# Causal convolution divided between engines: the last two channel chunks go to ScalarE products and GpSimd adds, and the order of the modulation tiles in the last head pair is rearranged to match

A Trainium2 kernel in raw Bass, reviewed for correctness before it was run.

## The reference

~~~python
import math
import jax, jax.numpy as jnp
from jax import lax
import numpy as np
D_MODEL = 2048
BATCH = 1
SEQ = 256
DEPTH = 1
ATTN_WIDTH = D_MODEL // 2
CONV_WIDTH = D_MODEL - ATTN_WIDTH
D_MIX = ATTN_WIDTH + CONV_WIDTH
DIFF_HEAD_DIM = 64
N_DIFF_HEADS = ATTN_WIDTH // (2 * DIFF_HEAD_DIM)
CONV_KERNEL = 31
Q_BLOCK = 128
PEER_HEADS = 8
PEER_KEYS = 128
N_EXPERTS = PEER_KEYS * PEER_KEYS
PEER_TOPK = 16
PEER_KEY_DIM = 256
PEER_TOK_BLOCK = 64
EPS = 1e-6
IN_COLS = 3 * ATTN_WIDTH + 2 * CONV_WIDTH
kernel_name = "hybrid_diffattn_conformer_peer_block"
def rms_norm(x, g):
    xf = x.astype(jnp.float32)
    y = xf * lax.rsqrt(jnp.mean(xf * xf, axis=-1, keepdims=True) + EPS)
    return (y * g.astype(jnp.float32)).astype(x.dtype)
def layer_norm(x, g, b):
    xf = x.astype(jnp.float32)
    mu = jnp.mean(xf, axis=-1, keepdims=True)
    var = jnp.mean(jnp.square(xf - mu), axis=-1, keepdims=True)
    y = (xf - mu) * lax.rsqrt(var + EPS)
    return (y * g.astype(jnp.float32) + b.astype(jnp.float32)).astype(x.dtype)
def lambda_init_fn(layer_idx):
    return 0.8 - 0.6 * math.exp(-0.3 * layer_idx)
def alibi_slopes(n_heads):
    return 2.0 ** (-8.0 * (np.arange(n_heads, dtype=np.float32) + 1.0) / n_heads)
def diff_attention(qkv, lq1, lk1, lq2, lk2, g_subln, lambda_init):
    B, S, _ = qkv.shape
    H, Dh = N_DIFF_HEADS, DIFF_HEAD_DIM
    q, k, v = jnp.split(qkv, 3, axis=-1)
    q = q.reshape(B, S, H, 2, Dh).transpose(0, 2, 3, 1, 4)
    k = k.reshape(B, S, H, 2, Dh).transpose(0, 2, 3, 1, 4)
    v = v.reshape(B, S, H, 2 * Dh).transpose(0, 2, 1, 3)
    lam = (jnp.exp(jnp.sum(lq1.astype(jnp.float32) * lk1.astype(jnp.float32)))
           - jnp.exp(jnp.sum(lq2.astype(jnp.float32) * lk2.astype(jnp.float32)))
           + lambda_init)
    slopes = jnp.asarray(alibi_slopes(H))
    scale = 1.0 / math.sqrt(Dh)
    n_blocks = S // Q_BLOCK
    q_blocks = jnp.moveaxis(q.reshape(B, H, 2, n_blocks, Q_BLOCK, Dh), 3, 0)
    starts = jnp.arange(n_blocks, dtype=jnp.int32) * Q_BLOCK
    k_pos = jnp.arange(S, dtype=jnp.int32)
    def block_fn(args):
        qb, start = args
        q_pos = start + jnp.arange(Q_BLOCK, dtype=jnp.int32)
        s = jnp.einsum('bhmqd,bhmkd->bhmqk', qb, k).astype(jnp.float32) * scale
        dist = (q_pos[:, None] - k_pos[None, :])
        bias = -slopes[:, None, None, None] * dist.astype(jnp.float32)
        s = jnp.where(dist >= 0, s + bias, -jnp.inf)
        p = jax.nn.softmax(s, axis=-1)
        a = p[:, :, 0] - lam * p[:, :, 1]
        return jnp.einsum('bhqk,bhkd->bhqd', a.astype(v.dtype), v)
    o = lax.map(block_fn, (q_blocks, starts))
    o = o.transpose(1, 0, 3, 2, 4).reshape(B, S, H, 2 * Dh)
    o = rms_norm(o, g_subln) * (1.0 - lambda_init)
    return o.reshape(B, S, ATTN_WIDTH)
def conformer_conv(glu_in, conv_w, conv_b, ln_g, ln_b):
    a, gate = jnp.split(glu_in, 2, axis=-1)
    u = a * jax.nn.sigmoid(gate)
    y = lax.conv_general_dilated(
        u, conv_w[:, None, :].astype(u.dtype), window_strides=(1,),
        padding=[(CONV_KERNEL - 1, 0)],
        dimension_numbers=('NWC', 'WIO', 'NWC'),
        feature_group_count=CONV_WIDTH)
    y = y + conv_b
    y = layer_norm(y, ln_g, ln_b)
    return jax.nn.silu(y)
def peer_ffn(h, w_q, k1, k2, u_tab, v_tab):
    B, S, D = h.shape
    T = B * S
    half = PEER_KEY_DIM // 2
    q = (h @ w_q).reshape(T, PEER_HEADS, PEER_KEY_DIM)
    hf = h.reshape(T, D)
    nb = T // PEER_TOK_BLOCK
    q_b = q.reshape(nb, PEER_TOK_BLOCK, PEER_HEADS, PEER_KEY_DIM)
    h_b = hf.reshape(nb, PEER_TOK_BLOCK, D)
    def block_fn(args):
        hb, qb = args
        s1 = jnp.einsum('thd,kd->thk', qb[..., :half], k1)
        s2 = jnp.einsum('thd,kd->thk', qb[..., half:], k2)
        v1, i1 = lax.top_k(s1, PEER_TOPK)
        v2, i2 = lax.top_k(s2, PEER_TOPK)
        cand = (v1[..., :, None] + v2[..., None, :]).reshape(
            PEER_TOK_BLOCK, PEER_HEADS, PEER_TOPK * PEER_TOPK)
        cand_idx = (i1[..., :, None] * PEER_KEYS + i2[..., None, :]).reshape(
            PEER_TOK_BLOCK, PEER_HEADS, PEER_TOPK * PEER_TOPK)
        top, pos = lax.top_k(cand, PEER_TOPK)
        idx = jnp.take_along_axis(cand_idx, pos, axis=-1)
        g = jax.nn.softmax(top.astype(jnp.float32), axis=-1)
        u = u_tab[idx]
        vv = v_tab[idx]
        act = jax.nn.gelu(jnp.einsum('thkd,td->thk', u, hb).astype(jnp.float32),
                          approximate=False) * g
        return jnp.einsum('thk,thkd->td', act.astype(vv.dtype), vv)
    out = lax.map(block_fn, (h_b, q_b))
    return out.reshape(B, S, D)
def setup_inputs(seed: int = 0) -> dict:
    key = jax.random.key(seed)
    ks = jax.random.split(key, 24)
    D = D_MODEL
    f32 = jnp.float32
    nrm = lambda k, shape, s: jax.random.normal(k, shape, f32) * s
    gain = lambda k, shape: 1.0 + nrm(k, shape, 0.05)
    return {
        "x": nrm(ks[0], (BATCH, SEQ, D), 1.0),
        "c": nrm(ks[1], (BATCH, D), 1.0),
        "w_ada": nrm(ks[2], (DEPTH, D, 6 * D), 0.2 * D ** -0.5),
        "b_ada": nrm(ks[3], (DEPTH, 6 * D), 0.01),
        "g_pre_mix": gain(ks[4], (DEPTH, D)),
        "g_post_mix": gain(ks[5], (DEPTH, D)),
        "g_pre_ffn": gain(ks[6], (DEPTH, D)),
        "g_post_ffn": gain(ks[7], (DEPTH, D)),
        "w_in": nrm(ks[8], (DEPTH, D, IN_COLS), D ** -0.5),
        "lambda_q1": nrm(ks[9], (DEPTH, DIFF_HEAD_DIM), 0.1),
        "lambda_k1": nrm(ks[10], (DEPTH, DIFF_HEAD_DIM), 0.1),
        "lambda_q2": nrm(ks[11], (DEPTH, DIFF_HEAD_DIM), 0.1),
        "lambda_k2": nrm(ks[12], (DEPTH, DIFF_HEAD_DIM), 0.1),
        "g_subln": gain(ks[13], (DEPTH, 2 * DIFF_HEAD_DIM)),
        "conv_w": nrm(ks[14], (DEPTH, CONV_KERNEL, CONV_WIDTH), CONV_KERNEL ** -0.5),
        "conv_b": nrm(ks[15], (DEPTH, CONV_WIDTH), 0.01),
        "conv_ln_g": gain(ks[16], (DEPTH, CONV_WIDTH)),
        "conv_ln_b": nrm(ks[17], (DEPTH, CONV_WIDTH), 0.01),
        "w_out": nrm(ks[18], (DEPTH, D_MIX, D), D_MIX ** -0.5),
        "peer_wq": nrm(ks[19], (DEPTH, D, PEER_HEADS * PEER_KEY_DIM), D ** -0.5),
        "peer_k1": nrm(ks[20], (DEPTH, PEER_KEYS, PEER_KEY_DIM // 2), (PEER_KEY_DIM // 2) ** -0.5),
        "peer_k2": nrm(ks[21], (DEPTH, PEER_KEYS, PEER_KEY_DIM // 2), (PEER_KEY_DIM // 2) ** -0.5),
        "peer_u": nrm(ks[22], (DEPTH, N_EXPERTS, D), D ** -0.5),
        "peer_v": nrm(ks[23], (DEPTH, N_EXPERTS, D), (PEER_HEADS * PEER_TOPK) ** -0.5),
    }
def reference(x, c, w_ada, b_ada, g_pre_mix, g_post_mix, g_pre_ffn, g_post_ffn,
              w_in, lambda_q1, lambda_k1, lambda_q2, lambda_k2, g_subln,
              conv_w, conv_b, conv_ln_g, conv_ln_b, w_out,
              peer_wq, peer_k1, peer_k2, peer_u, peer_v):
    for l in range(DEPTH):
        lambda_init = lambda_init_fn(l)
        mod = jax.nn.silu(c) @ w_ada[l] + b_ada[l]
        sh_m, sc_m, gt_m, sh_f, sc_f, gt_f = [m[:, None, :] for m in jnp.split(mod, 6, axis=-1)]
        h = rms_norm(x, g_pre_mix[l]) * (1.0 + sc_m) + sh_m
        proj = h @ w_in[l]
        qkv = proj[..., :3 * ATTN_WIDTH]
        glu_in = proj[..., 3 * ATTN_WIDTH:]
        y_attn = diff_attention(qkv, lambda_q1[l], lambda_k1[l], lambda_q2[l], lambda_k2[l],
                                g_subln[l], lambda_init)
        y_conv = conformer_conv(glu_in, conv_w[l], conv_b[l], conv_ln_g[l], conv_ln_b[l])
        mix = jnp.concatenate([y_attn, y_conv], axis=-1) @ w_out[l]
        x = x + gt_m * rms_norm(mix, g_post_mix[l])
        h = rms_norm(x, g_pre_ffn[l]) * (1.0 + sc_f) + sh_f
        ff = peer_ffn(h, peer_wq[l], peer_k1[l], peer_k2[l], peer_u[l], peer_v[l])
        x = x + gt_f * rms_norm(ff, g_post_ffn[l])
    return x
_drawn_inputs = setup_inputs
def setup_inputs(seed=0):
    import zlib
    import numpy as np
    out = dict(_drawn_inputs(seed))
    spreads = {}
    factors = {'g_pre_mix': 3.672,
     'g_post_mix': 4.355,
     'g_post_ffn': 8.0,
     'lambda_q1': 8.0,
     'lambda_k1': 8.0,
     'lambda_k2': 31.777,
     'g_subln': 5.113,
     'conv_b': 8.0,
     'conv_ln_g': 5.733,
     'conv_ln_b': 8.0,
     'lambda_q2': 2.778}
    for name, (base, spread) in spreads.items():
        noise = np.random.default_rng([zlib.crc32(name.encode()), seed]).standard_normal(out[name].shape)
        drawn = base * np.exp(spread * noise) if base else spread * noise
        out[name] = __import__('jax').numpy.asarray(drawn.astype(out[name].dtype))
    for name, factor in factors.items():
        out[name] = (out[name] * factor).astype(out[name].dtype)
    return out
~~~

## The kernel before

This version passed the check below.

Parts that the change does not touch are left out, as marked.

~~~python
from contextlib import ExitStack
import math
import concourse.bass as bass
from concourse import mybir
P = 128
D = 2048
T = 256
TD = 192
TS = T - TD
SLICES = P // TS
KC = D // P
HEADS = 8
HEAD_DIM = 64
TAPS = 31
PAD = TAPS - 1
CONV_CHUNKS = 8
PEER_HEADS = 8
KEYS = 128
TOPK = 16
EPS = 1e-6
LAMBDA_INIT = 0.8 - 0.6 * math.exp(-0.3 * 0)
SCALE = 1.0 / math.sqrt(HEAD_DIM)
SLOPES = [2.0 ** (-8.0 * (h + 1.0) / HEADS) for h in range(HEADS)]
FAR = 1e30
LOWEST = -3e38
RING = 8
UNIT = 1024
UCH = UNIT // P
BLOCKS = D // P
PAIRS = HEADS // 2
QK_BLOCKS = 4
SLOTS = 4
EXPERT_BLOCKS = KEYS
def at(i, step, first):
    return first if i is None else i * step + first
class Phase:
    def __init__(self, before, n, per, plain=()):
# ... lines 38 to 40 left out
        self.block, self.blocks = self.s // 2, per // 2
        self.splits = per - len(plain)
        self.h = before.h_end if before else 0
        self.h_end = self.h + n * self.splits
        assert self.splits % 2 == 0
    def nth(self, j):
        return self.h + sum(k not in self.plain for k in range(j))
    def count(self, j, i, back=0):
        return at(i, self.splits, self.nth(j) + 1 - back)
PH_WQ = Phase(None, BLOCKS // 4, 8)
PH_UP = Phase(PH_WQ, EXPERT_BLOCKS // 32, 16)
PH_MID = Phase(PH_UP, EXPERT_BLOCKS // 32, 16, plain=(1, 3, 7, 9, 11, 15))
PH_ROUTE = Phase(PH_MID, EXPERT_BLOCKS // 16, 16)
PH_DOWN = Phase(PH_ROUTE, EXPERT_BLOCKS // 8, 16)
N_A, N_W = 5 * KC, 2 * KC + 6 * PAIRS
W_QKV, W_OUT = KC, KC + 6 * PAIRS
A_GATE, A_FFN = 2 * KC, 3 * KC
MOD_ORDER = list(range(A_GATE))
for p in range(PAIRS):
    MOD_ORDER += [A_GATE + 4 * p, A_GATE + 4 * p + 1] + [A_FFN + p] * (p > 0)
    MOD_ORDER += [A_GATE + 4 * p + 2] + [A_FFN + p] * (p == 0) + [A_GATE + 4 * p + 3]
MOD_GATES = len(MOD_ORDER)
MOD_ORDER += range(A_FFN + PAIRS, N_A)
MOD_AT = {nth: n for n, nth in enumerate(MOD_ORDER)}
GATE_AT = [7, 7] + [min(2 * g + 8, g + 22) for g in range(2, KC)]
MIX_FIRST, MIX_SECOND = (0, 1, 4, 5), (2, 3, 6, 7)
B_UP = PH_UP.block
B_END = B_UP + EXPERT_BLOCKS
GROUPS = EXPERT_BLOCKS // 4
TOKEN_GROUPS = TD // 4
ROWS = PEER_HEADS * TOPK // SLICES
USE_FIRST, MASK_FIRST, PUT_FIRST = (5, 7, 9, 11, 13, 15), (4, 6, 8, 10, 12, 14), (7, 9, 11, 13, 15, 15)
USE, MASK, PUT = (1, 4, 6, 9, 12, 14), (0, 3, 5, 8, 11, 13), (3, 6, 8, 11, 14, 15)
DOTS_MID_FIRST, DOTS_MID = tuple(range(8, 16)), (1, 2, 5, 6, 9, 10, 13, 14)
DOTS_ROUTE_FIRST = DOTS_ROUTE = (0, 1, 3, 4, 5, 6, 8, 9, 11, 12, 13, 14)
N_MID_FIRST, N_MID, N_ROUTE_FIRST, N_ROUTE = (len(h) // 2 for h in (DOTS_MID_FIRST, DOTS_MID, DOTS_ROUTE_FIRST,
                                                                   DOTS_ROUTE))
ROW_MID = N_MID_FIRST
ROW_ROUTE_FIRST = ROW_MID + N_MID * (PH_MID.n - 1)
ROW_ROUTE = ROW_ROUTE_FIRST + N_ROUTE_FIRST
assert ROW_ROUTE + N_ROUTE * (PH_ROUTE.n - 1) == ROWS and N_MID_FIRST % 2 == N_MID % 2 == N_ROUTE_FIRST % 2 == N_ROUTE % 2 == 0
SUMS_FIRST, SUMS_AT = (6, 8, 9, 10, 12, 13, 14, 15), (0, 2, 4, 6, 8, 10, 12, 14)
# ... lines 83 to 85 left out
ALU = mybir.AluOpType
ACT = mybir.ActivationFunctionType
AXX = mybir.AxisListType.X
def build_block(nc, x, c, c_row, w_ada, w_gate_f, b_cols, g_cols, rows, w_front, lambdas, g_subln, conv_w,
                conv_vecs, peer_wq, peer_keys, peer_u, u_rows, peer_v, out):
    with ExitStack() as ctx:
        def sb(name, shape, dt=F32):
            return ctx.enter_context(nc.sbuf_tensor(name, shape, dt))
        def sem(name):
            return ctx.enter_context(nc.semaphore(name))
# ... lines 96 to 99 left out
        def region(start, *shape):
            n = int(math.prod(shape))
            v = big[:, start:start + n]
            if len(shape) == 2:
                v = v.rearrange("p (a b) -> p a b", b=shape[1])
            if len(shape) == 3:
                v = v.rearrange("p (a b c) -> p a b c", b=shape[1], c=shape[2])
            return v
# ... lines 108 to 112 left out
        qT = region(8192, KC, T)
        upad = region(10240, CONV_CHUNKS, T + PAD)
        mix_junk = region(10240, D)
        convT = region(12528, CONV_CHUNKS, T)
        sig = region(14576, CONV_CHUNKS, T)
        conv_sq = region(14576, CONV_CHUNKS, T)
        yT = region(16624, HEADS, T)
        qk = region(18672, 2 * QK_BLOCKS, T)
        v_tok = region(20720, 2, 2, T)
        acc_last = region(18672, D)
        gate_in_ring = region(20736, 2, D)
        probs = region(21744, 2, 2, 384)
        aT = region(23280, 2, 384)
        distm = region(24048, 384)
        o_n = region(24432, 2, T)
        conv_wt = region(24944, CONV_CHUNKS, TAPS)
        conv_v = region(25192, 3, CONV_CHUNKS)
        lam_in = region(25216, 4, HEAD_DIM)
        stat = region(25472, 2, T)
        gate_row = region(25984, D)
        g_row = region(28032, D)
        keysT = region(30080, 2, KEYS)
        diag = region(30464, 2, P)
        ff_tok = region(18432, 2, D)
        squares = region(8192, 8, 512)
        s_all = region(12288, 16, 2 * KEYS)
        rt = 0
        h_twice = region(8192, KC, P)
        h_tok = region(28672, D)
        acc = region(28672, D)
        f_second = region(12288, D)
        gate_f = region(4096, D)
        st = region(rt, 2, KEYS)
        st2 = region(rt + 256, 2, KEYS)
        cand = region(rt + 512, TOPK, TOPK)
        cand2 = region(rt + 768, TOPK * TOPK)
        picks = region(rt + 1024, 2, TOPK, TOPK)
# ... lines 150 to 161 left out
        with nc.sbuf_tensor("raw", [P, RING, UNIT], F32) as raw:
            pass
        w_low = sb("w_low", [P, RING, UNIT], F32R)
        with nc.sbuf_tensor("early", [P, 5 * D], F32) as early:
# ... lines 166 to 207 left out
        ps = ctx.enter_context(nc.psum_tensor("ps", [P, 8, 512], F32))
        x_saved = nc.dram_tensor("x_saved", (P, 2 * D), F32, kind="Internal").ap()
        gate_saved = nc.dram_tensor("gate_saved", (1, D), F32, kind="Internal").ap()
        gel_saved = nc.dram_tensor("gel_saved", (GROUPS, P, 4 * TD), F32, kind="Internal").ap()
        landed = [sem(f"landed{j}") for j in range(RING // 2)]
        mod_first = [sem(f"mod_first{j}") for j in range(SLOTS)]
        mod_in = [sem(f"mod_in{j}") for j in range(SLOTS)]
        w_in = [sem(f"w_in{j}") for j in range(SLOTS)]
        mod_used, w_used = sem("mod_used"), sem("w_used")
        c_in, x_in, small_in, bias_in, last_bias_in = (sem("c_in"), sem("x_in"), sem("small_in"), sem("bias_in"),
                                                       sem("last_bias_in"))
        late_in, g_row_in = sem("late_in"), sem("g_row_in")
        hi_ready, lo_ready, split_used, ada_used = (sem("hi_ready"), sem("lo_ready"), sem("split_used"),
                                                    sem("ada_used"))
        gemm_evac = sem("gemm_evac")
        consts, pool = sem("consts"), sem("pool")
        vec, s_first = sem("vec"), sem("s_first")
        silu_c = sem("silu_c")
        x_sq, x_var, x_root, x_diag, xn_ready = (sem("x_sq"), sem("x_var"), sem("x_root"), sem("x_diag"),
                                                 sem("xn_ready"))
        xn_put = sem("xn_put")
        mod_made, h_made_first = sem("mod_made"), sem("h_made_first")
        glu_done, sig_ready, glu_ready, tap = sem("glu_done"), sem("sig_ready"), sem("glu_ready"), sem("tap")
        qk_evac, v_evac = sem("qk_evac"), sem("v_evac")
        s_ready, s_read, neg_max, exp_done = sem("s_ready"), sem("s_read"), sem("neg_max"), sem("exp_done")
        a_ready, aT_ready, aT_copied = sem("a_ready"), sem("aT_ready"), sem("aT_copied")
        o_ready, o_ss, o_var, o_root, o_rcp = sem("o_ready"), sem("o_ss"), sem("o_var"), sem("o_root"), sem("o_rcp")
        on_ready, oT_ready, y_ready = sem("on_ready"), sem("oT_ready"), sem("y_ready")
        lam_dots, lam_e = sem("lam_dots"), sem("lam_e")
        chan_sum = sem("chan_sum")
        ln_sum, ln_mean, ln_cent, ln_sq, ln_var, ln_root, ln_n, z_ready = (
            sem("ln_sum"), sem("ln_mean"), sem("ln_cent"), sem("ln_sq"), sem("ln_var"), sem("ln_root"),
            sem("ln_n"), sem("z_ready"))
        gate_sum_ready, gate_made = sem("gate_sum_ready"), sem("gate_made")
        mix_first = sem("mix_first")
        mix_sq, mix_gated, m_var, m_root = sem("mix_sq"), sem("mix_gated"), sem("m_var"), sem("m_root")
        x2_ready, x2_sq, x2_var, x2_root, x2_diag = (sem("x2_ready"), sem("x2_sq"), sem("x2_var"),
                                                     sem("x2_root"), sem("x2_diag"))
        turned, mod_f, h_hi, h_ready = sem("turned"), sem("mod_f"), sem("h_hi"), sem("h_ready")
# ... lines 247 to 272 left out
        N_SMALL, N_LATE = 4, 4
        block = ctx.enter_context(nc.Block())
        def mod_arrived(n):
            if n < A_GATE:
                return mod_first[n % SLOTS], 16 * (n // SLOTS + 1)
            return mod_in[n % SLOTS], 16 * ((n - A_GATE) // SLOTS + 1)
        def w_arrived(n):
            return w_in[n % SLOTS], 16 * (n // SLOTS + 1)
        @block.sync
        def _(sp):
            def bring(ph, i, w, block0=0, after=None):
                for n in range(ph.blocks):
                    block = ph.block + n
                    if block < RING // 2 and i is None:
                        sp.wait_ge(mod_used, N_A - SLOTS + block + 1)
                    else:
                        sp.wait_ge(split_used, at(i, ph.per, 2 * block - RING + 2))
# ... lines 290 to 298 left out
            def w_load(n):
                if n >= SLOTS:
                    sp.wait_ge(w_used, n - SLOTS + 1)
                sp.dma_start(w_slots[n % SLOTS], w_front[n]).then_inc(w_in[n % SLOTS], 16)
            for n in range(A_GATE):
                if n >= SLOTS:
                    sp.wait_ge(mod_used, n - SLOTS + 1)
                sp.dma_start(mod_slots[n % SLOTS], w_ada[n]).then_inc(mod_first[n % SLOTS], 16)
                if n % 2:
                    w_load(n // 2)
# ... lines 309 to 334 left out
            def gate_loads(j, i):
                u = j + PH_WQ.per * (i or 0)
                for g in [g for g in range(KC) if GATE_AT[g] == u]:
                    if g < 2:
                        sp.wait_ge(y_ready, PAIRS)
                    else:
                        sp.wait_ge(ada_used, 2 * (g - 1))
# ... lines 342 to 364 left out
        def _(gp):
            gp.memset(ones[:, :], 1.0).then_inc(consts, 1)
            gp.memset(ident[:, :], 0.0).then_inc(pool, 1)
            gp.wait_ge(pool, 1)
            gp.affine_select(out=ident[:, :], in_=ident[:, :], compare_op=ALU.not_equal, fill=1.0, base=0,
                             pattern=[[-1, P]], channel_multiplier=1).then_inc(consts, 1)
            gp.iota(iota[:, :], pattern=[[1, P]], base=0, channel_multiplier=0,
                    allow_small_or_imprecise_dtypes=True).then_inc(consts, 1)
            gp.iota(distm[:, 0:128], pattern=[[-1, 128]], base=0, channel_multiplier=1,
                    allow_small_or_imprecise_dtypes=True).then_inc(pool, 1)
            gp.iota(distm[:, 128:384], pattern=[[-1, 256]], base=128, channel_multiplier=1,
                    allow_small_or_imprecise_dtypes=True).then_inc(pool, 1)
            gp.wait_ge(pool, 3)
            gp.affine_select(out=distm[:, 0:128], in_=distm[:, 0:128], compare_op=ALU.is_ge, fill=FAR, base=0,
                             pattern=[[-1, 128]], channel_multiplier=1).then_inc(consts, 1)
            gp.affine_select(out=distm[:, 128:384], in_=distm[:, 128:384], compare_op=ALU.is_ge, fill=FAR,
                             base=128, pattern=[[-1, 256]], channel_multiplier=1).then_inc(consts, 1)
            gp.memset(upad[:, :, 0:PAD], 0.0).then_inc(consts, 1)
            gp.memset(acc_gate, 0.0).then_inc(pool, 1)
            gp.wait_ge(pool, 4)
            gp.dma_start(acc_gate[0:1, :], rows[0:1, :]).then_inc(bias_in, 16)
            for n in range(A_GATE, N_A):
                gp.wait_ge(mod_used, max(A_GATE, n - SLOTS + 1))
                gp.dma_start(mod_slots[n % SLOTS], w_ada[n]).then_inc(mod_in[n % SLOTS], 16)
            gp.wait_ge(y_ready, PAIRS)
            gp.memset(acc_last, 0.0).then_inc(pool, 1)
            gp.wait_ge(pool, 5)
            gp.dma_start(acc_last[0:1, :], rows[1:2, :]).then_inc(last_bias_in, 16)
            def gather(n, table, where, done):
                gp.indirect_dma_start(where, None, table, bass.IndirectOffsetOnAxis(ap=row_ix[:, n:n + 1], axis=0))\
                    .then_inc(done, 16)
            v_rows = peer_v.rearrange("b p d -> (b p) d")
            gp.wait_ge(gate_f_saved, 16)
            gp.wait_ge(row_ix_in, 32)
            for n in range(ROWS):
                if n >= 2:
                    gp.wait_ge(row_used, n - 1)
                gather(n, u_rows, got[n % 2], row_in[n % 2])
            for n in range(ROWS):
                if n < 2:
                    gp.wait_ge(row_used, ROWS - 1 + n)
                elif n < 4:
                    gp.wait_ge(split_used, PH_DOWN.s)
                    gp.wait_ge(at_made, 1)
                else:
                    gp.wait_ge(v_row_used, n - 3)
                gather(n, v_rows, got[n % 4], v_row_in[n % 4])
        @block.scalar
        def _(act):
# ... lines 414 to 428 left out
            act.activation(cT[:, :], cT[:, :], ACT.Silu).then_inc(silu_c, 1)
            act.dma_start(conv_wt, conv_w).then_inc(late_in, 16)
            act.dma_start(conv_v, conv_vecs).then_inc(late_in, 16)
            act.dma_start(keysT[:, 0, :], peer_keys[0]).then_inc(late_in, 16)
            act.dma_start(keysT[:, 1, :], peer_keys[1]).then_inc(late_in, 16)
            for b in range(8):
                act.wait_ge(xn_ready, b + 1)
                act.activation(hT[:, 2 * b:2 * b + 2, :].rearrange("p a b -> p (a b)"), ps[:, b, :], ACT.Copy)\
                    .then_inc(xn_put, 1)
            for k in range(KC):
                act.wait_ge(xn_put, k // 2 + 1)
                act.wait_ge(mod_made, k + 1)
                act.activation(hT[:, k, :], hT[:, k, :], ACT.Identity, bias=modc[:, 0, k:k + 1],
                               scale=modc[:, 1, k:k + 1]).then_inc(h_made_first, 1)
            for ch in range(CONV_CHUNKS):
                if ch < 6:
                    act.wait_ge(glu_done, ch // 2 + 1)
                else:
                    act.wait_ge(w_used, KC)
                act.activation(sig[:, ch, :], ps[:, 4 + ch // 2, (ch % 2) * T:(ch % 2 + 1) * T], ACT.Sigmoid)\
                    .then_inc(sig_ready, 1)
            def put_qk(p, j):
                e = QK_BLOCKS * p + j
                act.wait_ge(w_used, W_QKV + 6 * p + j + 1)
                if p >= 2:
                    act.wait_ge(s_ready, 2 * p - 2)
                act.activation(qk[:, QK_BLOCKS * (p % 2) + j, :], ps[:, e % 2, 0:T], ACT.Copy).then_inc(qk_evac, 1)
            def put_v(p):
                act.wait_ge(w_used, W_QKV + 6 * p + 6)
                if p >= 2:
                    act.wait_ge(o_ready, 2 * p - 2)
                act.activation(v_tok[:, p % 2, :, :].rearrange("p a b -> p (a b)"), ps[:, 4, :], ACT.Copy)\
                    .then_inc(v_evac, 1)
            def exps(h):
                act.wait_ge(neg_max, h + 1)
                for m in range(2):
                    for qb, (a, b) in enumerate(((0, 128), (128, 384))):
                        done = act.activation(probs[:, h % 2, m, a:b], probs[:, h % 2, m, a:b], ACT.Exp,
                                              bias=mx[h % 2][:, 2 * m + qb:2 * m + qb + 1], scale=SCALE,
                                              accum_out=sums[h % 2][:, 2 * m + qb:2 * m + qb + 1])
                done.then_inc(exp_done, 1)
            def put_aT(h):
                act.wait_ge(aT_ready, h + 1)
                if h >= 2:
                    act.wait_ge(o_ready, h - 1)
                act.activation(aT[:, h % 2, :], ps[:, 6, 0:384], ACT.Copy).then_inc(aT_copied, 1)
            def head_squares(h):
                act.wait_ge(o_ready, h + 1)
# ... lines 477 to 480 left out
                    done = act.activation(o_n[:, h % 2, qb * P:(qb + 1) * P], ps[:, 7, col * P:(col + 1) * P], ACT.Square,
                                          accum_out=o_st[:, col:col + 1])
                done.then_inc(o_ss, 1)
            def head_norm(p):
                act.wait_ge(o_var, p + 1)
                act.activation(o_st[:, :], o_st[:, :], ACT.Sqrt).then_inc(o_root, 1)
                act.wait_ge(o_rcp, p + 1)
                for col in range(4):
                    done = act.activation(o_n[:, col // 2, (col % 2) * P:(col % 2 + 1) * P],
                                          ps[:, 7, col * P:(col + 1) * P], ACT.Copy, scale=o_st[:, col:col + 1])
                done.then_inc(on_ready, 1)
            def put_y(p):
                act.wait_ge(oT_ready, p + 1)
                act.activation(yT[:, 2 * p:2 * p + 2, :].rearrange("p a b -> p (a b)"), ps[:, 6, :], ACT.Copy,
                               scale=gsub[:, 0:1]).then_inc(y_ready, 1)
            act.dma_start(g_row, rows[2, :].partition_broadcast(P)).then_inc(g_row_in, 16)
            for p in range(PAIRS):
                put_qk(p, 0)
                if p:
                    put_aT(2 * p - 2)
                    exps(2 * p - 1)
                put_qk(p, 1)
                if p:
                    head_squares(2 * p - 2)
                    put_aT(2 * p - 1)
                put_qk(p, 2)
                if p:
                    head_squares(2 * p - 1)
                    head_norm(p - 1)
                put_qk(p, 3)
                if p:
                    put_y(p - 1)
                else:
                    act.wait_ge(lam_dots, 2)
                    act.activation(lam_exp, lam_sum, ACT.Exp).then_inc(lam_e, 1)
                exps(2 * p)
                put_v(p)
            exps(HEADS - 1)
            put_aT(HEADS - 2)
            act.wait_ge(ln_cent, 1)
            act.activation(conv_sq, convT, ACT.Square).then_inc(ln_sq, 1)
            head_squares(HEADS - 2)
            put_aT(HEADS - 1)
            act.wait_ge(ln_var, 1)
            act.activation(stat[:, 1, :], stat[:, 1, :], ACT.Sqrt).then_inc(ln_root, 1)
            for ch in range(CONV_CHUNKS):
                act.wait_ge(ln_n, 1 + ch // 4)
                act.activation(convT[:, ch, :], convT[:, ch, :], ACT.Silu, bias=conv_v[:, 2, ch:ch + 1],
                               scale=conv_v[:, 1, ch:ch + 1]).then_inc(z_ready, 1)
            head_squares(HEADS - 1)
            head_norm(PAIRS - 1)
            put_y(PAIRS - 1)
            act.wait_ge(gate_made, 4)
            act.dma_start(g_row, rows[3, :].partition_broadcast(P)).then_inc(g_row_in, 16)
# ... lines 535 to 557 left out
            def hi(ph, j, i):
                if j in ph.plain:
                    return
                s, h = ph.s + j, ph.nth(j)
                if j % 2 == 0:
                    act.wait_ge(landed[s // 2 % 4], at(i, 16 * ph.blocks // 4, 16 * (s // 8 + 1)))
                if h >= 2 or i is not None:
                    act.wait_ge(hi_used, ph.count(j, i, 2))
                    act.wait_ge(lo_ready, ph.count(j, i, 2))
                act.activation(w_hi[:, h % 2, :], raw[:, s % RING, :], ACT.Copy).then_inc(hi_ready, 1)
            def wq_hi(u):
                hi(PH_WQ, u % PH_WQ.per, u // PH_WQ.per or None)
# ... lines 570 to 593 left out
            act.wait_ge(w_used, N_W)
            act.wait_ge(mod_used, N_A)
            act.wait_ge(mod_f, 1)
            def turned_chunk(k):
                return ps[:, MIX_FIRST[k % 4], 0:T]
            def high_chunk(k):
                act.wait_ge(turned, k + 1)
                act.activation(h_full[:, k, :], turned_chunk(k), ACT.Identity, bias=modc[:, 2, k:k + 1],
                               scale=modc[:, 3, k:k + 1]).then_inc(h_put, 1)
                act.wait_ge(h_put, k + 1)
                act.activation(a_hi[:, k, :], h_full[:, k, :], ACT.Copy).then_inc(h_hi, 1)
            high_chunk(0)
            high_chunk(1)
# ... lines 607 to 609 left out
            def put_q(blk):
                bank = (MIX_SECOND + MIX_FIRST)[blk // 2]
                act.activation(qT[:, blk, :], ps[:, bank, (blk % 2) * T:(blk % 2 + 1) * T], ACT.Copy)\
                    .then_inc(gemm_evac, 1)
            def copy_scores(k):
                n = (0, 1, 4, 5, 2, 3, 6, 7)[k]
                act.wait_ge(sc_ready, k + 1)
                act.activation(s_all[:, 2 * n:2 * n + 2, :],
                               ps[:, MIX_SECOND[k % 4], :].rearrange("p (a b) -> p a b", a=2), ACT.Copy)\
                    .then_inc(sc_copied, 1)
            act.activation(ident_r[:, :], ident[:, :], ACT.Copy).then_inc(ident_put, 1)
            wq_hi(KC)
            act.wait_ge(split_used, KC)
# ... lines 623 to 635 left out
            def put_low(b0, i, per):
                act.wait_ge(split_used, at(i, 2 * per, 2 * b0 + 2))
                act.activation(low[:, :], ps[:, b0 % 2, TD:2 * TD], ACT.Copy).then_inc(low_put, 1)
            def gelu(b0, i, per):
                b = b0 - B_UP
# ... lines 641 to 652 left out
            def put_weights(g, i):
                act.wait_ge(oh_used, at(i, 6, g + 1))
                act.activation(routed_by_token[:, bass.ds(at(i, 24, 4 * g), 4), :],
                               ps[:, 2 + g % 6, :].rearrange("p (a b) -> p a b", a=4), ACT.Copy).then_inc(w_evac, 1)
            def route(j, i, put_at):
                for g in range(6):
# ... lines 659 to 748 left out
            def put_second(b):
                act.wait_ge(split_used, PH_DOWN.s_end - 1 + b // 6)
                act.activation(f_second[:, (b - 4) * 512:(b - 3) * 512], ps[:, b, :], ACT.Copy).then_inc(f_put_act, 1)
            def f_squares(tt, g):
                if tt:
# ... lines 754 to 775 left out
        def _(pe):
# ... lines 777 to 833 left out
            def qk_block(p, j):
                e, n = QK_BLOCKS * p + j, W_QKV + 6 * p + j
                if e < 2:
                    pe.wait_ge(glu_ready, 2 * e + 2)
                else:
                    pe.wait_ge(qk_evac, e - 1)
# ... lines 840 to 894 left out
            for p in range(PAIRS):
# ... lines 896 to 908 left out
                else:
                    pe.wait_ge(glu_ready, CONV_CHUNKS)
                v_half(p, 0)
                scores(2 * p)
# ... lines 913 to 923 left out
            def mix_step(half, j, banks=range(4)):
                n = W_OUT + 8 * half + j
                pe.wait_ge(*w_arrived(n))
                for k in range(2):
# ... lines 928 to 930 left out
                    else:
                        pe.wait_ge(y_ready, j + 1 if j < 3 else PAIRS)
                    for bank in banks:
                        tt, cols = bank // 2, k * UNIT + (bank % 2) * 512
# ... lines 935 to 939 left out
                elif j == 7:
                    done.then_inc(mix_first, 1)
            pe.wait_ge(qk_evac, QK_BLOCKS * PAIRS)
            pe.wait_ge(v_evac, PAIRS)
            mix_step(0, 0)
            turn_probs(HEADS - 2)
            pe.wait_ge(s_read, HEADS)
            over_channels(0)
            mix_step(0, 1)
# ... lines 949 to 959 left out
            pe.wait_ge(ln_var, 1)
            pe.wait_ge(y_ready, PAIRS)
            for g in range(4):
                done = pe.matmul(ps[:, MIX_SECOND[g], :], ones[:, :], acc_gate[:, g * 512:(g + 1) * 512],
# ... lines 964 to 1022 left out
            for u in range(KC, 2 * KC):
                query_blocks(u)
                if u == 2 * KC - 6:
                    pe.wait_ge(gemm_evac, 8)
                    pe.wait_ge(late_in, 16 * N_LATE)
                    for k in range(4):
                        expert_scores(k)
# ... lines 1030 to 1127 left out
        def _(dve):
# ... lines 1129 to 1182 left out
            def gate_f_step(n):
# ... lines 1184 to 1189 left out
                dve.scalar_tensor_tensor(acc_last[:, half], gate_in_ring[:, g % 2, half], cT[:, g:g + 1],
                                         acc_last[:, half], ALU.mult, ALU.add).then_inc(ada_used, 1)
            def column_sum(nth):
                n, group, k = MOD_AT[nth], (nth // A_FFN) * 2 + nth % 2, (nth % A_FFN) // 2
                dve.wait_ge(*mod_arrived(n))
                dve.tensor_tensor_reduce(mod_slots[n % SLOTS], mod_slots[n % SLOTS], c_all, 1.0, 0.0, ALU.mult, ALU.add,
                                         macc[:, group, k:k + 1]).then_inc(mod_used, 1)
            def gate_step(k):
                n = MOD_AT[A_GATE + k]
                dve.wait_ge(*mod_arrived(n))
                if k == 0:
                    dve.wait_ge(bias_in, 16)
                else:
                    dve.wait_ge(mod_used, n)
                dve.scalar_tensor_tensor(acc_gate, mod_slots[n % SLOTS], cT[:, k:k + 1], acc_gate, ALU.mult, ALU.add)\
                    .then_inc(mod_used, 1)
            def column_sums(a, b):
                for nth in range(a, b):
                    column_sum(A_FFN + nth)
            dve.wait_ge(x_sq, 2)
            dve.tensor_scalar(x_st[:, :], x_st[:, :], 1.0 / D, EPS, ALU.mult, ALU.add).then_inc(x_var, 1)
# ... lines 1211 to 1235 left out
            def conv_taps(a, b):
                for step in range(a, b):
                    ch, j = 2 * (step // (2 * TAPS)) + step % 2, step % (2 * TAPS) // 2
                    if j == 0:
                        dve.tensor_scalar(convT[:, ch, :], upad[:, ch, 0:T], conv_wt[:, ch, 0:1],
                                          conv_v[:, 0, ch:ch + 1], ALU.mult, ALU.add).then_inc(tap, 1)
                    else:
                        dve.wait_ge(tap, step - 1)
                        dve.scalar_tensor_tensor(convT[:, ch, :], upad[:, ch, j:j + T], conv_wt[:, ch, j:j + 1],
                                                 convT[:, ch, :], ALU.mult, ALU.add).then_inc(tap, 1)
            s_read_m = (s_first, s_read)
            def head_scores(h):
                dve.wait_ge(s_ready, h + 1)
                if h >= 2:
# ... lines 1250 to 1259 left out
                dve.tensor_scalar(mx[h % 2], mx[h % 2], -SCALE, None, ALU.mult).then_inc(neg_max, 1)
            def head_combine(h):
                p, r = probs[:, h % 2], rcp[h % 2]
                dve.wait_ge(exp_done, h + 1)
# ... lines 1264 to 1271 left out
                done.then_inc(a_ready, 1)
            def heads_variance(p):
                dve.wait_ge(o_ss, 2 * p + 2)
                dve.tensor_scalar(o_st[:, :], o_st[:, :], 1.0 / P, EPS, ALU.mult, ALU.add).then_inc(o_var, 1)
            def heads_scale(p):
                dve.wait_ge(o_root, p + 1)
                dve.reciprocal(o_st[:, :], o_st[:, :]).then_inc(o_rcp, 1)
            def sum_channels(src):
                dve.tensor_reduce(stat[:, 1, :], src.rearrange("p c t -> p t c"), AXX, ALU.add).then_inc(chan_sum, 1)
            for ch in range(CONV_CHUNKS):
                dve.wait_ge(sig_ready, ch + 1)
                dve.tensor_tensor(upad[:, ch, PAD:PAD + T], ps[:, ch // 2, (ch % 2) * T:(ch % 2 + 1) * T],
                                  sig[:, ch, :], ALU.mult).then_inc(glu_ready, 1)
            dve.wait_ge(glu_ready, CONV_CHUNKS)
            dve.wait_ge(late_in, 16 * N_LATE)
            conv_taps(0, 22)
            gate_step(0)
            conv_taps(22, 42)
            gate_step(1)
            conv_taps(42, 62)
            gate_step(2)
            column_sums(0, 1)
            head_scores(0)
            gate_step(3)
            dve.wait_ge(lam_e, 1)
            link(dve.tensor_tensor(neg_lam, lam_exp[:, 1:2], lam_exp[:, 0:1], ALU.subtract))
            link(dve.tensor_scalar(neg_lam, neg_lam, -LAMBDA_INIT, None, ALU.add))
            for p in range(1, PAIRS):
                t0, g0 = 2 * TAPS * p, 4 * p
                head_combine(2 * p - 2)
                head_scores(2 * p - 1)
                gate_step(g0)
                conv_taps(t0, t0 + 10)
                head_combine(2 * p - 1)
                conv_taps(t0 + 10, t0 + 24)
                gate_step(g0 + 1)
                column_sums(p, p + 1)
                heads_variance(p - 1)
                conv_taps(t0 + 24, t0 + 30)
                heads_scale(p - 1)
                conv_taps(t0 + 30, t0 + 46)
                gate_step(g0 + 2)
                conv_taps(t0 + 46, t0 + 62)
                head_scores(2 * p)
                gate_step(g0 + 3)
            head_combine(HEADS - 2)
            head_scores(HEADS - 1)
            dve.wait_ge(tap, TAPS * CONV_CHUNKS)
            sum_channels(convT)
            column_sums(4, 5)
            dve.wait_ge(ln_sum, 1)
            dve.tensor_scalar(stat[:, 0, :], ps[:, 2, 0:T], 1.0 / (P * CONV_CHUNKS), None, ALU.mult)\
                .then_inc(ln_mean, 1)
            dve.wait_ge(ln_mean, 1)
            dve.tensor_tensor(convT, convT, bcast_t(stat[:, 0, :], 8), ALU.subtract).then_inc(ln_cent, 1)
            head_combine(HEADS - 1)
            dve.wait_ge(ln_sq, 1)
            sum_channels(conv_sq)
            column_sums(5, 7)
            dve.wait_ge(ln_sum, 2)
            dve.tensor_scalar(stat[:, 1, :], ps[:, 3, 0:T], 1.0 / (P * CONV_CHUNKS), EPS, ALU.mult, ALU.add)\
                .then_inc(ln_var, 1)
            column_sums(7, 8)
            dve.wait_ge(ln_root, 1)
            link(dve.reciprocal(stat[:, 1, :], stat[:, 1, :]))
            dve.wait_ge(ln_cent, 1)
            for half in range(2):
                chans = convT[:, 4 * half:4 * half + 4, :]
                dve.tensor_tensor(chans, chans, bcast_t(stat[:, 1, :], 4), ALU.mult).then_inc(ln_n, 1)
            column_sums(8, 11)
            heads_variance(PAIRS - 1)
            column_sums(11, 12)
            heads_scale(PAIRS - 1)
            column_sums(12, 19)
            dve.wait_ge(gate_sum_ready, 1)
            dve.wait_ge(g_row_in, 16)
            for g in range(4):
                cols = slice(g * 512, (g + 1) * 512)
                dve.tensor_tensor(gate_row[:, cols], ps[:, MIX_SECOND[g], :], g_row[:, cols], ALU.mult)\
                    .then_inc(gate_made, 1)
            column_sums(19, 22)
            dve.wait_ge(gate_made, 4)
            def gate_mix(half, n):
                cols = slice(half * UNIT + n % 2 * 512, half * UNIT + (n % 2 + 1) * 512)
                dve.tensor_tensor(mg[:, n // 2, cols], ps[:, (MIX_FIRST, MIX_SECOND)[half][n], :], gate_row[:, cols],
                                  ALU.mult).then_inc(mix_gated, 1)
            dve.wait_ge(w_used, W_OUT + 8)
            for n in range(4):
                if n >= 2:
                    dve.wait_ge(mix_sq, n - 1)
                gate_mix(0, n)
            column_sums(22, 2 * KC - 1)
            def gate_tile(tt):
                if tt:
                    dve.wait_ge(w_used, N_W)
                else:
                    dve.wait_ge(mix_first, 1)
                gate_mix(1, 2 * tt)
                dve.wait_ge(mix_sq, 4 + 2 * tt + 1)
                gate_mix(1, 2 * tt + 1)
            def mod_columns():
                dve.wait_ge(mod_used, N_A)
                dve.tensor_tensor(modc[:, 2, :], macc[:, 2, :], b_col[:, 2, :], ALU.add)
                link(dve.tensor_tensor(modc[:, 3, :], macc[:, 3, :], b_col[:, 3, :], ALU.add))
                dve.tensor_tensor(modc[:, 3, :], modc[:, 3, :], g_col[:, 1, :], ALU.mult).then_inc(mod_f, 1)
            def wq_lo(u):
                lo(PH_WQ, u % PH_WQ.per, u // PH_WQ.per or None)
# ... lines 1379 to 1403 left out
            residual(1)
            column_sums(2 * KC - 1, 2 * KC)
            x2_variance(0)
            x2_diagonal(0)
# ... lines 1408 to 1622 left out
CHAIN_STEPS = 14
def kernel(x, c, w_ada, b_ada, g_pre_mix, g_post_mix, g_pre_ffn, g_post_ffn, w_in, lambda_q1, lambda_k1,
# ... lines 1625 to 1673 left out
    aps = {n: nc.dram_tensor("in_" + n, a.shape, mybir.dt.from_np(a.dtype), kind="ExternalInput").ap()
           for n, a in arrays.items()}
    out = nc.dram_tensor("out_0", (T, D), F32, kind="ExternalOutput").ap()
# ... lines 1677 to 1680 left out
~~~

## The change

The change relieves VectorE of a quarter of the depthwise convolution. ScalarE forms each tap's product after tap 0 for chunks 6 and 7 into a ring of four buffers that borrows the idle `gate_row` space, and GpSimd accumulates them into `convT`. The VectorE time freed in the last head pair is filled with ten modulation column sums. `MOD_ORDER` is rebuilt so that the weight tiles arrive in the order in which VectorE now consumes them.

~~~diff
--- before.py
+++ after.py
@@ -55,14 +55,21 @@
 N_A, N_W = 5 * KC, 2 * KC + 6 * PAIRS
 W_QKV, W_OUT = KC, KC + 6 * PAIRS
 A_GATE, A_FFN = 2 * KC, 3 * KC
 MOD_ORDER = list(range(A_GATE))
-for p in range(PAIRS):
+for p in range(PAIRS - 1):
     MOD_ORDER += [A_GATE + 4 * p, A_GATE + 4 * p + 1] + [A_FFN + p] * (p > 0)
     MOD_ORDER += [A_GATE + 4 * p + 2] + [A_FFN + p] * (p == 0) + [A_GATE + 4 * p + 3]
+SUMS_LAST_PAIR = (2, 2, 2, 2, 2)
+FFN_AT_LAST = [PAIRS - 1 + sum(SUMS_LAST_PAIR[:n]) for n in range(len(SUMS_LAST_PAIR) + 1)]
+FFN_EARLY = FFN_AT_LAST[-1]
+MOD_ORDER += [A_GATE + 12] + [A_FFN + k for k in range(FFN_AT_LAST[0], FFN_AT_LAST[2])] + [A_GATE + 13]
+MOD_ORDER += [A_FFN + k for k in range(FFN_AT_LAST[2], FFN_AT_LAST[4])] + [A_GATE + 14]
+MOD_ORDER += [A_FFN + k for k in range(FFN_AT_LAST[4], FFN_EARLY)] + [A_GATE + 15]
 MOD_GATES = len(MOD_ORDER)
-MOD_ORDER += range(A_FFN + PAIRS, N_A)
+MOD_ORDER += range(A_FFN + FFN_EARLY, N_A)
 MOD_AT = {nth: n for n, nth in enumerate(MOD_ORDER)}
+DVE_CHUNKS = CONV_CHUNKS - 2
 GATE_AT = [7, 7] + [min(2 * g + 8, g + 22) for g in range(2, KC)]
 MIX_FIRST, MIX_SECOND = (0, 1, 4, 5), (2, 3, 6, 7)
 B_UP = PH_UP.block
 B_END = B_UP + EXPERT_BLOCKS
@@ -130,8 +137,9 @@
         lam_in = region(25216, 4, HEAD_DIM)
         stat = region(25472, 2, T)
         gate_row = region(25984, D)
         g_row = region(28032, D)
+        products = region(25984, 4, 2 * T)
         keysT = region(30080, 2, KEYS)
         diag = region(30464, 2, P)
         ff_tok = region(18432, 2, D)
         squares = region(8192, 8, 512)
@@ -227,8 +235,9 @@
                                                  sem("xn_ready"))
         xn_put = sem("xn_put")
         mod_made, h_made_first = sem("mod_made"), sem("h_made_first")
         glu_done, sig_ready, glu_ready, tap = sem("glu_done"), sem("sig_ready"), sem("glu_ready"), sem("tap")
+        tap_product, tap_added = sem("tap_product"), sem("tap_added")
         qk_evac, v_evac = sem("qk_evac"), sem("v_evac")
         s_ready, s_read, neg_max, exp_done = sem("s_ready"), sem("s_read"), sem("neg_max"), sem("exp_done")
         a_ready, aT_ready, aT_copied = sem("a_ready"), sem("aT_ready"), sem("aT_copied")
         o_ready, o_ss, o_var, o_root, o_rcp = sem("o_ready"), sem("o_ss"), sem("o_var"), sem("o_root"), sem("o_rcp")
@@ -382,11 +391,21 @@
             gp.memset(upad[:, :, 0:PAD], 0.0).then_inc(consts, 1)
             gp.memset(acc_gate, 0.0).then_inc(pool, 1)
             gp.wait_ge(pool, 4)
             gp.dma_start(acc_gate[0:1, :], rows[0:1, :]).then_inc(bias_in, 16)
+            last_chans = convT[:, DVE_CHUNKS:CONV_CHUNKS, :].rearrange("p a b -> p (a b)")
+            def add_tap(j):
+                gp.wait_ge(tap_product, 2 * (j + 1))
+                if j > 1:
+                    gp.wait_ge(tap_added, j - 1)
+                gp.tensor_tensor(last_chans, last_chans, products[:, j % 4, :], ALU.add).then_inc(tap_added, 1)
             for n in range(A_GATE, N_A):
                 gp.wait_ge(mod_used, max(A_GATE, n - SLOTS + 1))
                 gp.dma_start(mod_slots[n % SLOTS], w_ada[n]).then_inc(mod_in[n % SLOTS], 16)
+                nth = n - A_GATE - SLOTS
+                if 0 <= nth < TAPS // 2:
+                    add_tap(2 * nth + 1)
+                    add_tap(2 * nth + 2)
             gp.wait_ge(y_ready, PAIRS)
             gp.memset(acc_last, 0.0).then_inc(pool, 1)
             gp.wait_ge(pool, 5)
             gp.dma_start(acc_last[0:1, :], rows[1:2, :]).then_inc(last_bias_in, 16)
@@ -492,29 +511,50 @@
             def put_y(p):
                 act.wait_ge(oT_ready, p + 1)
                 act.activation(yT[:, 2 * p:2 * p + 2, :].rearrange("p a b -> p (a b)"), ps[:, 6, :], ACT.Copy,
                                scale=gsub[:, 0:1]).then_inc(y_ready, 1)
+            def tap_products(j):
+                if j == 0:
+                    act.wait_ge(glu_ready, CONV_CHUNKS)
+                    act.wait_ge(late_in, 16 * N_LATE)
+                if j >= 5:
+                    act.wait_ge(tap_added, j - 4)
+                for n in range(2):
+                    ch = DVE_CHUNKS + n
+                    if j == 0:
+                        act.activation(convT[:, ch, :], upad[:, ch, 0:T], ACT.Identity, bias=conv_v[:, 0, ch:ch + 1],
+                                       scale=conv_wt[:, ch, 0:1]).then_inc(tap_product, 1)
+                    else:
+                        act.activation(products[:, j % 4, n * T:(n + 1) * T], upad[:, ch, j:j + T], ACT.Copy,
+                                       scale=conv_wt[:, ch, j:j + 1]).then_inc(tap_product, 1)
+            def two_taps(m):
+                for j in range(2 * m, min(2 * m + 2, TAPS)):
+                    tap_products(j)
             act.dma_start(g_row, rows[2, :].partition_broadcast(P)).then_inc(g_row_in, 16)
             for p in range(PAIRS):
                 put_qk(p, 0)
+                two_taps(4 * p)
                 if p:
                     put_aT(2 * p - 2)
                     exps(2 * p - 1)
                 put_qk(p, 1)
                 if p:
                     head_squares(2 * p - 2)
                     put_aT(2 * p - 1)
+                two_taps(4 * p + 1)
                 put_qk(p, 2)
                 if p:
                     head_squares(2 * p - 1)
                     head_norm(p - 1)
+                two_taps(4 * p + 2)
                 put_qk(p, 3)
                 if p:
                     put_y(p - 1)
                 else:
                     act.wait_ge(lam_dots, 2)
                     act.activation(lam_exp, lam_sum, ACT.Exp).then_inc(lam_e, 1)
                 exps(2 * p)
+                two_taps(4 * p + 3)
                 put_v(p)
             exps(HEADS - 1)
             put_aT(HEADS - 2)
             act.wait_ge(ln_cent, 1)
@@ -1295,9 +1335,9 @@
             gate_step(3)
             dve.wait_ge(lam_e, 1)
             link(dve.tensor_tensor(neg_lam, lam_exp[:, 1:2], lam_exp[:, 0:1], ALU.subtract))
             link(dve.tensor_scalar(neg_lam, neg_lam, -LAMBDA_INIT, None, ALU.add))
-            for p in range(1, PAIRS):
+            for p in range(1, PAIRS - 1):
                 t0, g0 = 2 * TAPS * p, 4 * p
                 head_combine(2 * p - 2)
                 head_scores(2 * p - 1)
                 gate_step(g0)
@@ -1313,44 +1353,62 @@
                 gate_step(g0 + 2)
                 conv_taps(t0 + 46, t0 + 62)
                 head_scores(2 * p)
                 gate_step(g0 + 3)
+            def sums_last_pair(n):
+                column_sums(FFN_AT_LAST[n], FFN_AT_LAST[n + 1])
+            head_combine(HEADS - 4)
+            head_scores(HEADS - 3)
+            gate_step(12)
+            sums_last_pair(0)
+            head_combine(HEADS - 3)
+            sums_last_pair(1)
+            gate_step(13)
+            heads_variance(PAIRS - 2)
+            sums_last_pair(2)
+            heads_scale(PAIRS - 2)
+            sums_last_pair(3)
+            gate_step(14)
+            sums_last_pair(4)
+            head_scores(HEADS - 2)
+            gate_step(15)
             head_combine(HEADS - 2)
             head_scores(HEADS - 1)
-            dve.wait_ge(tap, TAPS * CONV_CHUNKS)
+            dve.wait_ge(tap, TAPS * DVE_CHUNKS)
+            dve.wait_ge(tap_added, TAPS - 1)
             sum_channels(convT)
-            column_sums(4, 5)
+            column_sums(13, 14)
             dve.wait_ge(ln_sum, 1)
             dve.tensor_scalar(stat[:, 0, :], ps[:, 2, 0:T], 1.0 / (P * CONV_CHUNKS), None, ALU.mult)\
                 .then_inc(ln_mean, 1)
             dve.wait_ge(ln_mean, 1)
             dve.tensor_tensor(convT, convT, bcast_t(stat[:, 0, :], 8), ALU.subtract).then_inc(ln_cent, 1)
             head_combine(HEADS - 1)
             dve.wait_ge(ln_sq, 1)
             sum_channels(conv_sq)
-            column_sums(5, 7)
+            column_sums(14, 16)
             dve.wait_ge(ln_sum, 2)
             dve.tensor_scalar(stat[:, 1, :], ps[:, 3, 0:T], 1.0 / (P * CONV_CHUNKS), EPS, ALU.mult, ALU.add)\
                 .then_inc(ln_var, 1)
-            column_sums(7, 8)
+            column_sums(16, 17)
             dve.wait_ge(ln_root, 1)
             link(dve.reciprocal(stat[:, 1, :], stat[:, 1, :]))
             dve.wait_ge(ln_cent, 1)
             for half in range(2):
                 chans = convT[:, 4 * half:4 * half + 4, :]
                 dve.tensor_tensor(chans, chans, bcast_t(stat[:, 1, :], 4), ALU.mult).then_inc(ln_n, 1)
-            column_sums(8, 11)
+            column_sums(17, 20)
             heads_variance(PAIRS - 1)
-            column_sums(11, 12)
+            column_sums(20, 21)
             heads_scale(PAIRS - 1)
-            column_sums(12, 19)
+            column_sums(21, 26)
             dve.wait_ge(gate_sum_ready, 1)
             dve.wait_ge(g_row_in, 16)
             for g in range(4):
                 cols = slice(g * 512, (g + 1) * 512)
                 dve.tensor_tensor(gate_row[:, cols], ps[:, MIX_SECOND[g], :], g_row[:, cols], ALU.mult)\
                     .then_inc(gate_made, 1)
-            column_sums(19, 22)
+            column_sums(26, 29)
             dve.wait_ge(gate_made, 4)
             def gate_mix(half, n):
                 cols = slice(half * UNIT + n % 2 * 512, half * UNIT + (n % 2 + 1) * 512)
                 dve.tensor_tensor(mg[:, n // 2, cols], ps[:, (MIX_FIRST, MIX_SECOND)[half][n], :], gate_row[:, cols],
@@ -1359,9 +1417,9 @@
             for n in range(4):
                 if n >= 2:
                     dve.wait_ge(mix_sq, n - 1)
                 gate_mix(0, n)
-            column_sums(22, 2 * KC - 1)
+            column_sums(29, 2 * KC - 1)
             def gate_tile(tt):
                 if tt:
                     dve.wait_ge(w_used, N_W)
                 else:
~~~

## The check

The check is the build for the chip, then a run in the instruction-level simulator with its race detector on. The run must end, and the outputs must be finite and agree with the reference within bounds. The ways it can end:

A. it passes
B. a data race: two accesses to the same memory (SBUF, PSUM or DRAM) that nothing orders, a PSUM bank conflict among them
C. a semaphore race: a wait that different increments can meet, or an increment or clear that is not ordered with a wait and can change what the wait sees
D. deadlock or hang: instructions wait on each other for ever, whether the build finds the cycle, the simulator stops, or the run times out
E. NaN or inf turns up in an output or on the way
F. wrong values: finite, but they differ from the reference by more than the check allows
G. a read of memory that was never written or still holds another tile's data, or an access out of bounds
H. the build refuses the kernel: no space, an operand or instruction that the hardware rules do not allow, or a check of the builder such as low-precision accumulation
I. the chip stops the program with an error

## The review, before the run

**Modulation order.** Three pairs of five entries fill positions 32–46. After them come g12 at 47, s3–s6 at 48–51, g13 at 52, s7–s10 at 53–56, g14 at 57, s11–s12 at 58–59 and g15 at 60. `MOD_GATES` is 61, and 19 further sums make 80. VectorE's calls follow this order, and the later ranges 13–14, 14–16, 16–17, 17–20, 20–21, 21–26, 26–29, 29–31 and 31–32 leave no gap. Safe.

**Tap counts.** VectorE issues 62 + 2·62 = 186 = `TAPS * DVE_CHUNKS` steps. GpSimd issues adds for nth 0..14, so j runs 1..30, matching `wait_ge(tap_added, TAPS - 1)`. Safe.

**Product ring.** Tap j reuses the slot of j−4 behind `act.wait_ge(tap_added, j - 4)`, and j=4 is the first use of slot 0. `add_tap` waits for `2 * (j + 1)` products and for its own previous add. Safe.

**Memory.** `products` covers 25984–28032, exactly `gate_row`. `gate_row` is written only after the normalisation, which waits for all adds. `g_row` starts at 28032. The `upad` padding must already be ordered for VectorE before the GLU, so `glu_ready` carries that order to ScalarE. `conv_wt` and `conv_v` are covered by `late_in`. An alias in the omitted region definitions cannot be excluded, but the space looks free.

**Operands and numerics.** Copy with a per-partition scale and Identity with bias and scale are already used in this kernel. The add is fp32 in SBUF, and the tap order is unchanged.

**Cross-engine progress.** This is the place that deserves the least trust. GpSimd now both issues the modulation loads and waits for ScalarE's products. The Trainium skill's PSUM page says that the ScalarE, VectorE and GpSimd queues are strict FIFO. A blocked `add_tap` therefore also blocks every later `dma_start` on that queue.

In pairs 1 and 2 there is slack. For example, `head_combine(3)` needs load 42, which stands behind `add_tap(12)`, and ScalarE has issued taps up to 17 before `put_aT(3)`.

The last pair differs:

- VectorE runs `head_combine(4)`, `head_scores(5)`, `gate_step(12)` (n=47), `sums_last_pair(0)` (n=48 and 49), and only then `head_combine(HEADS - 3)`, which is head 5.
- `column_sum` for n=49 waits for `mod_in[1]` ≥ 16·((49−32)//4+1) = 80. The loads on that semaphore are 33, 37, 41, 45 and 49, so load 49 itself is required.
- GpSimd issues load 48 and then, with nth = 48−36 = 12, runs `add_tap(25)` and `add_tap(26)`. Load 49 comes after both. `add_tap(26)` waits for `tap_product` ≥ 54.
- ScalarE at p=3 issues `two_taps(12)`, taps 24 and 25, which brings `tap_product` to 52. Tap 26 is in `two_taps(4 * p + 1)` = `two_taps(13)`, placed after `put_aT(2 * p - 1)` = `put_aT(5)`.
- `put_aT(5)` waits for `aT_ready` ≥ 6. That is the transpose of head 5's combined probabilities, so it needs the sixth `a_ready`, which `head_combine(5)` raises.

The cycle closes. GpSimd's `add_tap(26)` waits for ScalarE's tap 26, which sits behind `put_aT(5)`. That waits for TensorE's transpose, which waits for VectorE's `head_combine(5)`. That sits behind the column sum on tile 49, whose load sits behind `add_tap(26)`.

No timing escapes it, because each step is program order or a semaphore. The four tile slots do not help, since load 49 is held back by the add and not by a full slot. The expected stuck state is `tap_product` 52 against 54, `mod_in[1]` 64 against 80, and `aT_ready` 5 against 6.

Everything leading up to this point was traced and proceeds. Tap 25 needs `tap_added` ≥ 21, from load iteration 46, which needs `mod_used` ≥ 43 (g8), and that is reached. Load 48 needs `mod_used` ≥ 45, met by s2 at position 44.

Chances: A 3%, B 2%, C 1%, D 91%, E 0.5%, F 1%, G 0.5%, H 0.5%, I 0.5%.

Forecast: D.

## The result

The version deadlocked.

~~~text
DeadlockException: Deadlock detected!
simulate(): machine quiescent with 17 timeline(s) still parked — deadlock:
  core 0 I-11087: parked on DeviceAcquire { device: Engine { engine: DVE, component: WAIT_STAGE }, role: OTHER, parts: DeviceParts { mask: 65535, mode: 0 } }
  core 0 I-11088: parked on DeviceAcquire { device: Engine { engine: DVE, component: WAIT_STAGE }, role: OTHER, parts: DeviceParts { mask: 65535, mode: 0 } }
  core 0 I-11089: parked on DeviceAcquire { device: Engine { engine: DVE, component: WAIT_STAGE }, role: OTHER, parts: DeviceParts { mask: 65535, mode: 0 } }
  core 0 I-1792: parked on SemWait { wait: SyncWait { sync_type: semaphore, id: 156, ant_name: Some("aT_ready"), wait_mode: sem_ge_imm, wait_value: Some(6), wait_reg: None }, receive_overhead_ns: 4 }
  core 0 I-192: parked on SemWait { wait: SyncWait { sync_type: semaphore, id: 117, ant_name: Some("w_used"), wait_mode: sem_ge_imm, wait_value: Some(37), wait_reg: None }, receive_overhead_ns: 0 }
  core 0 I-4194: parked on SemWait { wait: SyncWait { sync_type: semaphore, id: 155, ant_name: Some("a_ready"), wait_mode: sem_ge_imm, wait_value: Some(6), wait_reg: None }, receive_overhead_ns: 12 }
  core 0 I-8711: parked on SemWait { wait: SyncWait { sync_type: semaphore, id: 109, ant_name: Some("mod_in1"), wait_mode: sem_ge_imm, wait_value: Some(80), wait_reg: None }, receive_overhead_ns: 7 }
  core 0 I-8713: parked on DeviceAcquire { device: Engine { engine: DVE, component: WAIT_STAGE }, role: OTHER, parts: DeviceParts { mask: 65535, mode: 0 } }
  core 0 I-8715: parked on DeviceAcquire { device: Engine { engine: DVE, component: WAIT_STAGE }, role: OTHER, parts: DeviceParts { mask: 65535, mode: 0 } }
  core 0 I-8717: parked on DeviceAcquire { device: Engine { engine: DVE, component: WAIT_STAGE }, role: OTHER, parts: DeviceParts { mask: 65535, mode: 0 } }
  core 0 I-8718: parked on DeviceAcquire { device: Engine { engine: DVE, component: WAIT_STAGE }, role: OTHER, parts: DeviceParts { mask: 65535, mode: 0 } }
  core 0 I-8720: parked on DeviceAcquire { device: Engine { engine: DVE, component: WAIT_STAGE }, role: OTHER, parts: DeviceParts { mask: 65535, mode: 0 } }
  core 0 I-898: parked on SemWait { wait: SyncWait { sync_type: semaphore, id: 147, ant_name: Some("tap_product"), wait_mode: sem_ge_imm, wait_value: Some(54), wait_reg: None }, receive_overhead_ns: 8 }
~~~

## The repair

A later version passed the same check. Against the failing version:

~~~diff
--- before.py
+++ after.py
@@ -63,18 +63,20 @@
 FFN_AT_LAST = [PAIRS - 1 + sum(SUMS_LAST_PAIR[:n]) for n in range(len(SUMS_LAST_PAIR) + 1)]
 FFN_EARLY = FFN_AT_LAST[-1]
 MOD_ORDER += [A_GATE + 12] + [A_FFN + k for k in range(FFN_AT_LAST[0], FFN_AT_LAST[2])] + [A_GATE + 13]
 MOD_ORDER += [A_FFN + k for k in range(FFN_AT_LAST[2], FFN_AT_LAST[4])] + [A_GATE + 14]
 MOD_ORDER += [A_FFN + k for k in range(FFN_AT_LAST[4], FFN_EARLY)] + [A_GATE + 15]
 MOD_GATES = len(MOD_ORDER)
 MOD_ORDER += range(A_FFN + FFN_EARLY, N_A)
 MOD_AT = {nth: n for n, nth in enumerate(MOD_ORDER)}
 DVE_CHUNKS = CONV_CHUNKS - 2
+TAPS_BEHIND = ((2, 4, 5, 5, 6) + (8, 9, 11, 11, 14) + (16, 17, 18, 20, 22) +
+               (24, 24, 24, 26, 26, 26, 26, 26, 28, 28, 28, 28, 28, 30))
 GATE_AT = [7, 7] + [min(2 * g + 8, g + 22) for g in range(2, KC)]
 MIX_FIRST, MIX_SECOND = (0, 1, 4, 5), (2, 3, 6, 7)
 B_UP = PH_UP.block
 B_END = B_UP + EXPERT_BLOCKS
 GROUPS = EXPERT_BLOCKS // 4
 TOKEN_GROUPS = TD // 4
 ROWS = PEER_HEADS * TOPK // SLICES
 USE_FIRST, MASK_FIRST, PUT_FIRST = (5, 7, 9, 11, 13, 15), (4, 6, 8, 10, 12, 14), (7, 9, 11, 13, 15, 15)
 USE, MASK, PUT = (1, 4, 6, 9, 12, 14), (0, 3, 5, 8, 11, 13), (3, 6, 8, 11, 14, 15)
@@ -396,21 +398,21 @@
             def add_tap(j):
                 gp.wait_ge(tap_product, 2 * (j + 1))
                 if j > 1:
                     gp.wait_ge(tap_added, j - 1)
                 gp.tensor_tensor(last_chans, last_chans, products[:, j % 4, :], ALU.add).then_inc(tap_added, 1)
             for n in range(A_GATE, N_A):
                 gp.wait_ge(mod_used, max(A_GATE, n - SLOTS + 1))
                 gp.dma_start(mod_slots[n % SLOTS], w_ada[n]).then_inc(mod_in[n % SLOTS], 16)
                 nth = n - A_GATE - SLOTS
-                if 0 <= nth < TAPS // 2:
-                    add_tap(2 * nth + 1)
-                    add_tap(2 * nth + 2)
+                if 0 <= nth < len(TAPS_BEHIND):
+                    for j in range(TAPS_BEHIND[nth - 1] if nth else 0, TAPS_BEHIND[nth]):
+                        add_tap(j + 1)
             gp.wait_ge(y_ready, PAIRS)
             gp.memset(acc_last, 0.0).then_inc(pool, 1)
             gp.wait_ge(pool, 5)
             gp.dma_start(acc_last[0:1, :], rows[1:2, :]).then_inc(last_bias_in, 16)
             def gather(n, table, where, done):
                 gp.indirect_dma_start(where, None, table, bass.IndirectOffsetOnAxis(ap=row_ix[:, n:n + 1], axis=0))\
                     .then_inc(done, 16)
             v_rows = peer_v.rearrange("b p d -> (b p) d")
             gp.wait_ge(gate_f_saved, 16)
~~~

## Which parts matter

Each of these was run through the same check:

- only the part of the repair at lines 72 to 72 (from `GATE_AT = [7, 7] + [min(2 * g + 8, g + 22) for g in range(2, KC)]`) of the failing version: deadlocked, as before

## Why

**The fault.** GpSimd issues the modulation loads and also makes the tap additions, in one program order:

`if 0 <= nth < TAPS // 2:` / `add_tap(2 * nth + 1)` / `add_tap(2 * nth + 2)`

This places two additions behind every load from n=36 to n=50. In the last pair that pace runs ahead of ScalarE, and the load that would let ScalarE advance stands behind an addition.

In code order on each engine:

- GpSimd: load 48, `add_tap(25)`, `add_tap(26)`, load 49.
- ScalarE at p=3: `two_taps(12)` (taps 24 and 25), `put_aT(4)`, `put_qk(3, 1)`, `put_aT(5)`, then `two_taps(13)` (tap 26).
- VectorE: `gate_step(12)` (n=47), `sums_last_pair(0)` (n=48 and 49), then `head_combine(HEADS - 3)` (head 5).

The waits follow from this:

- `add_tap(26)` waits for `tap_product` ≥ 54. Taps 0 to 25 give 52.
- Tap 26 is behind `put_aT(5)`, which waits for `aT_ready` ≥ 6.
- The message shows `a_ready` ≥ 6 parked, which fits TensorE's transpose of head 5. Its code is left out.
- That increment comes from `head_combine(5)`, which is behind the column sum on tile 49. The sum waits for `mod_in[1]` ≥ 16·((49−32)//4+1) = 80, so load 49 itself must have landed.
- Load 49 is behind `add_tap(26)`.

All four thresholds are in the message: 54, 6, 6 and 80. The wait for `w_used` ≥ 37 fits `w_load(40)` on SP and looks like a consequence. The `DeviceAcquire` lines name VectorE's wait stage and look like instructions queued behind its stuck one.

**The repair.** `TAPS_BEHIND` holds the cumulative number of additions behind each load, and the rewritten loop uses it. The entry for load 48 (nth 12) is 18. Load 49 therefore stands behind additions only up to 18, the last of whose products ScalarE makes in `two_taps(9)` at p=2. Tile 49 arrives, head 5 is combined, and ScalarE goes on. This removes the cycle and does not hide it.

The later entries matter too. By hand count (not run alone), the old pace had at least two more cycles:

- `add_tap(28)` stood before load 50, while tap 28 is behind `head_norm(2)`. That needs `heads_variance(2)`, which comes after the sums on tiles 50 and 51.
- `add_tap(30)` stood before load 51, while tap 30 is behind `exps(6)`. That needs `head_scores(6)`, which comes after the sums and gate steps on tiles 51 to 59.

The table puts additions 25 and 26 behind load 54, 27 and 28 behind load 59, and 29 and 30 behind load 64.

Delay is also limited from the other side. `act.wait_ge(tap_added, j - 4)` stands in front of `put_aT`, so tap 25 needs addition 21. VectorE's `dve.wait_ge(tap_added, TAPS - 1)` precedes the sum on tile 61. Load 64 needs `mod_used` ≥ 61, which tile 60 supplies, so additions behind load 65 or later would deadlock again.

**What the parts show.** The part applied alone, at line 72, appears to be the insertion of the table, which nothing reads without the loop. It deadlocked as before. The loop alone would name an undefined table (not run). Both parts are needed as written.

**Not settled.** The run got past pairs 1 and 2 with the old pace, and no run combined that pace there with the later entries, so whether the changed entries there are needed is open. The message prints wait thresholds, not current semaphore values.

## On a chip

The fault would hang a chip too: the cycle consists only of program order on each engine and semaphore waits, and no timing breaks it. The Trainium skill's page on debugging hangs names an unsatisfiable set of semaphore waits as a cause of kernel hangs, and says that an execute which outlives the timeout comes back as `NRT_TIMEOUT` or with status 1204; no chip run is shown.

## The review in hindsight

The review forecast D and named the cycle that occurred. The deciding step was to write out three engines' orders for p=3 with tile and tap numbers: load 49 after `add_tap(26)`, tap 26 in `two_taps(13)` after `put_aT(5)`, and `head_combine(HEADS - 3)` after the sum on tile 49. Its predicted thresholds, 54, 80 and 6, are those the simulator printed.

It was also right to reject the slot count as an escape: load 49 was held by an addition, not by a full ring.

One limit is that it stopped at the first cycle. Applying the same count to `add_tap(28)` and `add_tap(30)` shows at least two more behind it, so a reader might have supposed that moving taps 25 and 26 alone would be enough. That does not affect the forecast.

Its remaining doubt about an alias of `products` is answered by the later version, which leaves that region unchanged and passed.

## What to carry to other kernels

When work with a semaphore wait is added to a queue that also issues loads, every later load on that queue inherits that wait. For each such wait, find the producer's place in its own program order, list what it waits for first, and check that none of this needs a load behind the new wait. Do this with numbers for every iteration, above all where the consumer's order changes, as in the last pair here, where pairs 1 and 2 went through at the same pace. If a ring also makes the producer wait for the new work, check the bound on the other side: too much delay can close a cycle as well.
